# A change to a kernel

A Trainium2 kernel in raw Bass. Each change is traced through the code before it is run; then its result is given, and at the end why.

## The inputs

From the reference program:

~~~python
D_MODEL = 1024
BATCH = 1
SEQ = 256
DEPTH = 2
DEC_BATCH = 8
DEC_SEQ = 4
PAST_LEN = 1024
PAGE_SIZE = 128
HG_HEADS = 4
HG_DIM = 128
HG_WIDTH = HG_HEADS * HG_DIM
SSM_HEADS = 8
SSM_HEAD_DIM = 64
SSM_WIDTH = SSM_HEADS * SSM_HEAD_DIM
SSM_GROUPS = 2
SSM_STATE = 128
SSM_CONV = 4
SSM_CONV_DIM = SSM_WIDTH + 2 * SSM_GROUPS * SSM_STATE
ATT_WINDOWS = (128, 512, 2048)
ATT_DILATIONS = (1, 4, 16)
ATT_N_GROUPS = 3
ATT_HEADS = 4
ATT_HEAD_DIM = 64
ATT_WIDTH = ATT_HEADS * ATT_HEAD_DIM
ATT_KEYS = 128
ATT_BLOCK = 128
ATT_SCALE = ATT_HEAD_DIM ** -0.5
SCAN_CHUNK = 64
OFF_HG = 0
OFF_SSM = OFF_HG + 4 * HG_WIDTH
OFF_ATT = OFF_SSM + SSM_WIDTH + SSM_CONV_DIM + SSM_HEADS
OFF_GATE = OFF_ATT + ATT_N_GROUPS * 3 * ATT_WIDTH
N_IN = OFF_GATE + 3 * D_MODEL
D_FF = 11 * D_MODEL // 4
N_EXPERTS = 8
TOP_K = 2
D_FF_EXPERT = 7 * D_MODEL // 2
N_DENSE = (DEPTH + 1) // 2
N_MOE = DEPTH // 2
EPS = 1e-6
kernel_name = 'hybrid_hgrn2_ssd_dilated_decoder_step'
~~~

The reference program's inputs, by name, type and shape:

~~~text
x_prompt: float32 [1, 256, 1024]
x_sample: float32 [8, 4, 1024]
state_hgrn: float32 [2, 8, 4, 128, 128]
state_ssm: float32 [2, 8, 8, 64, 128]
state_conv: float32 [2, 8, 3, 1024]
cache_kv_w128: float32 [2, 8, 128, 2, 4, 64]
cache_kv_w512: float32 [2, 8, 512, 2, 4, 64]
cache_kv_w2048: float32 [2, 8, 1024, 2, 4, 64]
w_in: float32 [2, 1024, 8968]
mix_norm: float32 [2, 1024]
hgrn_lb_logits: float32 [2, 512]
hgrn_norm: float32 [2, 128]
ssm_conv_w: float32 [2, 4, 1024]
ssm_conv_b: float32 [2, 1024]
ssm_dt_bias: float32 [2, 8]
ssm_a_log: float32 [2, 8]
ssm_d: float32 [2, 8]
ssm_norm: float32 [2, 512]
att_q_norm: float32 [2, 3, 64]
att_k_norm: float32 [2, 3, 64]
w_out_hgrn: float32 [2, 512, 1024]
w_out_ssm: float32 [2, 512, 1024]
w_out_att: float32 [2, 256, 1024]
w_o: float32 [2, 1024, 1024]
ffn_norm: float32 [2, 1024]
w_ffn_up: float32 [1, 1024, 5632]
w_ffn_down: float32 [1, 2816, 1024]
w_router: float32 [1, 1024, 8]
w_moe_up: float32 [1, 8, 1024, 7168]
w_moe_down: float32 [1, 8, 3584, 1024]
~~~

## The kernel

This version passes the check below. Parts that the changes do not touch are left out, as marked.

~~~python
from contextlib import ExitStack
import concourse.bass as bass
from concourse import mybir
F32 = mybir.dt.float32
I32 = mybir.dt.int32
U32 = mybir.dt.uint32
ALU = mybir.AluOpType
ACT = mybir.ActivationFunctionType
AX = mybir.AxisListType
P = 128
D = 1024
KT = D // P
TP, DB, DS = 256, 8, 4
TS = DB * DS
T = TP + TS
DEPTH = 2
# ... lines 17 to 19 left out
TAIL = CONV - 1
NEXP = 8
# ... lines 22 to 32 left out
BLK = [(0, 128), (128, 128), (256, 32)]
LEVELS = [1, 2, 4, 8, 16, 32, 64, 128]
PADW = TAIL + TP
PADT = PADW + DB * (TAIL + DS)
CW = PADT - TAIL
SLAB = 2048
RING = 4
# ... lines 40 to 45 stand in the diff
NS_HG, NS_SSM, NS_AG, NS_OUT, NS_WO = 8, 6, 21, 5, 4
N_PROJ = 2 * (NS_HG + NS_SSM + NS_AG)
# ... lines 48 to 71 left out
def hybrid_decoder(nc, x_prompt, x_sample, state_hgrn, state_ssm, state_conv, cache_kv_w128, cache_kv_w512,
# ... lines 73 to 78 left out
    with ctx:
        def sb(name, shape, dt=F32):
            return ctx.enter_context(nc.sbuf_tensor(name, shape, dt))
        def sem(name):
            return ctx.enter_context(nc.semaphore(name))
        mem = sb("mem", [P, 18816 + 16384 + RING * SLAB])
        arena = mem[:, 0:18816]
        over = mem[:, 18816:18816 + 16384]
        ring = mem[:, 18816 + 16384:18816 + 16384 + RING * SLAB]
        slot = [ring[:, i * SLAB:(i + 1) * SLAB] for i in range(RING)]
        xT = sb("xT", [P, KT, T])
# ... lines 90 to 92 left out
        eslot = [mem[:, MOE0 + i * ESLAB:MOE0 + (i + 1) * ESLAB] for i in range(MRING)]
        def view(base, at, *shape):
            n = 1
            for s in shape:
                n *= s
            v = base[:, at:at + n]
            if len(shape) == 2:
                v = v.rearrange("p (a b) -> p a b", a=shape[0])
            elif len(shape) == 3:
                v = v.rearrange("p (a b c) -> p a b c", a=shape[0], b=shape[1])
            return v
# ... lines 104 to 156 left out
        whole = [view(arena, 4608, 9, 256), view(arena, 6912, 9, 256), view(hflat, 0, 9, 256),
                 view(arena, 11520, 9, 256), view(arena, 13824, 9, 256), view(arena, 16128, 9, 256)]
# ... lines 159 to 165 left out
        pT2 = view(arena, 9216 + 5 * P, 4, P)
        pTn = view(arena, 9216 + 9 * P, AG, P)
# ... lines 168 to 183 stand in the diff
        top = view(arena, 10008, 3, NEXP)
# ... lines 185 to 196 stand in the diff
        rounds = arena[0:1, 10832:10833].bitcast(I32)
        rstd = arena[:, 10836:10836 + T]
        assert 10836 + T <= MOE0
# ... lines 200 to 217 left out
        reset = sb("reset", [P, T])
# ... lines 219 to 225 stand in the diff
        hv = sb("hv", [SH, DEPTH, 3])
        wdt = sb("wdt", [P, KT, SH])
        dskip = sb("dskip", [P, DEPTH, 4])
# ... lines 229 to 232 left out
        bank = [ctx.enter_context(nc.psum_tensor(f"bank{i}", [P, 512], F32)) for i in range(8)]
        signals = {name: sem(name) for name in PER | FFN_PER}
        raised = dict.fromkeys(PER | FFN_PER, 0)
        def at(name, L, k=1):
            return signals[name], L * PER[name] + k
        def at_norm(name, L, which, k=1):
# ... lines 239 to 247 left out
        bank_filled = [sem(f"bank_filled{i}") for i in range(8)]
        bank_drained = [sem(f"bank_drained{i}") for i in range(8)]
        slab_in = [sem(f"slab_in{i}") for i in range(RING)]
        st_out = sem("st_out")
        ident_ready, consts_ready, vecs_in, x_in = map(sem, ("ident_ready", "consts_ready", "vecs_in", "x_in"))
        lb_ready, wdt_in, cstate_in, stored = map(sem, ("lb_ready", "wdt_in", "cstate_in", "stored"))
# ... lines 254 to 262 left out
        jobs, fills = {}, [0] * 8
        def job(key, b):
            assert key not in jobs, key
            jobs[key] = (b, fills[b])
            fills[b] += 1
# ... lines 268 to 400 left out
        for L in range(DEPTH):
            job(("vecs", L), 4)
        for L in range(DEPTH):
            job(("dskip", L), 4)
        for L in range(DEPTH):
            plan_mixer(L)
            if L == 0:
# ... lines 408 to 415 stand in the diff
        def drained(key):
            b, n = jobs[key]
            return bank_drained[b], n + 1
        def psum(key):
            return bank[jobs[key][0]]
# ... lines 421 to 462 left out
        for L in range(DEPTH):
            plan_slabs(L)
        first_slab = [0, NS_MIX + NS_DENSE]
        def slab(n, nr, w):
# ... lines 467 to 485 stand in the diff
            loop_raised[name] += 1
            return loop_signals[name], 1
        def expert(r, e):
            return r * NEXP + e
        def advance(eng, *names):
            for name in names:
                eng.sem_inc(loop_signals[name], LOOP[name])
        eslabs = []
        for part in ("A", "B"):
            steps = [(0, 2), (2, 2), (4, 2), (6, 2)] if part == "A" else [(0, 3), (3, 3), (6, 2)]
# ... lines 496 to 500 left out
        slab_here = [sem(f"slab_here{i}") for i in range(MRING)]
# ... lines 502 to 513 left out
        def _(sp):
# ... lines 515 to 524 left out
            def store(dst, src):
                sp.dma_start(dst, src).then_inc(stored, 16)
                stores[0] += 1
# ... lines 528 to 543 left out
            for L in range(DEPTH):
# ... lines 545 to 621 left out
                for g, dst in enumerate((p_kv128, p_kv512, p_kv2048)):
                    for b in range(2):
                        if g == 0 and b == 0:
                            continue
                        r = dst[L, 0].rearrange("w two h d -> w (two h d)")
                        store(r[(b * P if g else 0):(b * P if g else 0) + P, :], kvtok[:, b, g, :])
# ... lines 628 to 641 stand in the diff
                        if n >= MRING:
# ... lines 643 to 648 stand in the diff
                            w = 4 * (FA if kind[1] == "A" else FB)
# ... lines 650 to 660 stand in the diff
                sp.wait_ge(s0_in[i], 16 * 4 * DEPTH)
                sp.wait_ge(h0_in[i], 16 * 4 * DEPTH)
        @block.gpsimd
        def _(pool):
            count = [0]
            def step(ins):
                count[0] += 1
                ins.then_inc(pool_order, 1)
                pool.wait_ge(pool_order, count[0])
# ... lines 670 to 672 left out
            gp = nc.gpsimd
# ... lines 674 to 724 left out
            for L in range(DEPTH):
# ... lines 726 to 771 left out
                for m in range(KT):
                    for br in range(2):
# ... lines 774 to 779 stand in the diff
            opened = [0] * 8
            n_slab = [0]
            def open_bank(key):
                b, n = jobs[key]
                assert opened[b] == n, key
                opened[b] += 1
                if n > 0:
                    pe.wait_ge(bank_drained[b], n)
                return bank[b]
            def close_bank(ins, key):
                ins.then_inc(bank_filled[jobs[key][0]], 1)
            def put(out, lhsT, rhs, start=True, stop=True):
                return mm(out, lhsT, rhs, start=start, stop=stop, skip_group_check=True)
            def turn(out, in_):
                k, m = in_.shape
                if m == P:
                    return nc.tensor.transpose(out, in_, ident[0:k, 0:k])
                return put(out, in_, ident[0:k, 0:k])
# ... lines 798 to 836 left out
            def token_rows(key, src, blk, tiles, fourfold=True):
                t0, n = BLK[blk]
# ... lines 839 to 1279 left out
            def mixer(L):
# ... lines 1281 to 1333 left out
                        sample_heads(L, pair - 1)
# ... lines 1335 to 1340 stand in the diff
                    w = take_slab(KT, 256)
# ... lines 1342 to 1355 left out
            def router_tile(m):
                if m == 0:
                    pe.wait_ge(w_router_in, 16)
# ... lines 1359 to 1361 left out
                pe.wait_ge(router_x, m + 1)
# ... lines 1363 to 1367 left out
                pe.wait_ge(router_sq, m + 1)
# ... lines 1369 to 1373 left out
                for b, (t0, n) in enumerate(BLK):
                    key = ("htok", b, m // 4)
                    rows = open_bank(key) if m % 4 == 0 else psum(key)
# ... lines 1377 to 1379 left out
            def dense(L):
# ... lines 1381 to 1397 left out
                for m in range(KT):
                    acc = open_bank(("down", L, m))
                    for half in range(2):
                        w = take_slab(h, P)
                        for k in range(h):
                            if m == 0:
                                pe.wait_ge(*drained(("up", L, half * h + k, 1)))
# ... lines 1405 to 1417 left out
            pe.wait_ge(vecs_in, 16 * 14 * DEPTH)
            for L in range(DEPTH):
                acc = open_bank(("vecs", L))
                ins = turn(acc[:, 0:V_N], arena[0:V_N, 3 * D + P * L:3 * D + P * L + P])
                close_bank(ins, ("vecs", L))
            for L in range(DEPTH):
# ... lines 1424 to 1431 stand in the diff
                for c in range(b + 1):
                    rows = P if c < b else n
                    to = ones[0:P, 0:n] if c < b else causal[0:n, 0:n]
                    put(acc[0:n, 8 * b:8 * b + 8], to, chosen[0:rows, c, :], b == 0, False)
# ... lines 1436 to 1481 stand in the diff
                        kind, k0, nk = eslabs[n]
                        f = FA if kind[1] == "A" else FB
                        pe.wait_ge(*eslab_in(it, n))
                        w = eslab_view(n)
                        for i in range(nk):
                            k = k0 + i
                            strips = w[:, i, :].rearrange("p (j q c) -> p q j c", q=4, c=32)
# ... lines 1489 to 1495 stand in the diff
                        pe.wait_ge(*eslab_in(it, n))
                        w = eslab_view(n)
                        for i in range(4):
                            t = 4 * c + i
                            for b in range(TT):
                                for o in range(4):
                                    ins = put(bank[y_bank[b // 2]][32 * o:32 * o + 32, 256 * (b % 2):256 * (b % 2) + 256],
# ... lines 1503 to 1522 stand in the diff
                    for n in range(8, 11):
                        slab_product(n, gate_bank)
# ... lines 1525 to 1563 stand in the diff
            def step(ins):
                count[0] += 1
                ins.then_inc(act_order, 1)
                act.wait_ge(act_order, count[0])
# ... lines 1568 to 1573 left out
            def empty(ins, key):
                ins.then_inc(bank_drained[jobs[key][0]], 1)
                act.wait_ge(*drained(key))
            def fn(out, in_, f, **kw):
                return nc.scalar.activation(out, in_, f, **kw)
            def copy_out(out, key, src):
                act.wait_ge(*filled(key))
                empty(fn(out, src, ACT.Copy), key)
# ... lines 1582 to 1844 left out
            for L in range(DEPTH):
                vr = arena[:, 3 * D + P * L:3 * D + P * L + P]
                rows = [(V_MIX, mix_norm[L].rearrange("(a p) -> a p", p=P)),
# ... lines 1848 to 1866 left out
            for L in range(DEPTH):
# ... lines 1868 to 1871 left out
                empty(fn(vecs[:, L, V_SN:V_N], psum(key)[:, V_SN:V_N], ACT.Copy), key)
            for L in range(DEPTH):
# ... lines 1874 to 1884 stand in the diff
                ins.then_inc(router_sq, 1)
                act.wait_ge(router_sq, m + 1)
                if m == 5:
                    token_copies(0)
            step(fn(t_ln[:, 0:1], eps[:, :], ACT.Ln))
            key = ("sums", 0)
# ... lines 1891 to 1897 stand in the diff
            token_copies(1)
            act.wait_ge(top_apart, 1)
# ... lines 1900 to 1915 stand in the diff
                        ex, f, n = (exA, FA, done_after["gA"]) if part == "A" else (exB, FB, done_after["gB"])
                        act.wait_ge(*lat("m_slab", it, n))
# ... lines 1918 to 1938 stand in the diff
            ve = nc.vector
            def step(ins):
                count[0] += 1
                ins.then_inc(dve_order, 1)
                dve.wait_ge(dve_order, count[0])
# ... lines 1944 to 1946 left out
            def empty(ins, key):
                ins.then_inc(bank_drained[jobs[key][0]], 1)
                dve.wait_ge(*drained(key))
            def tt(out, a, b, op):
                return ve.tensor_tensor(out, a, b, op)
# ... lines 1952 to 1978 left out
            def hgrn_inputs(L):
# ... lines 1980 to 1998 left out
                dst = xpad[:, :, PADW:PADT].rearrange("p m (b c) -> p m b c", b=DB)[:, :, :, 0:TAIL]
# ... lines 2000 to 2279 left out
            def mixer(L):
# ... lines 2281 to 2343 left out
                    sample_heads(L, pair)
# ... lines 2345 to 2352 stand in the diff
                    say(tt(gates[:, m, :], gates[:, m, :], gates[:, 16 + m, :], ALU.add), "mixed_ready", L, m + 1)
                for m in range(KT):
# ... lines 2355 to 2363 left out
                    if L == DEPTH - 1:
                        g = V_FFN + m
                        ins = ve.tensor_scalar(hT[:, m, :], xT[:, m, :], vecs[:, L, g:g + 1], None, ALU.mult)
                        ins.then_inc(router_x, 1)
                        dve.wait_ge(router_x, m + 1)
# ... lines 2369 to 2484 left out
            step(tt(pick, iota[:, 0:NEXP].unsqueeze(1).unsqueeze(1).to_broadcast([P, 3, 2, NEXP]),
                    topf[:, :, 0:2].unsqueeze(3).to_broadcast([P, 3, 2, NEXP]), ALU.is_equal))
# ... lines 2487 to 2557 stand in the diff
                        ex, f, k0 = (exA, FA, 0) if part == "A" else (exB, FB, TT)
                        for b in range(TT):
                            x = ex[:, b, :]
                            dve.wait_ge(*lat("m_exp", it, k0 + b + 1))
                            sigmoid_times(x, x, bank[b][:, 0:f]).then_inc(*lup("m_gated"))
                    def hidden(part):
                        ex, f, k0 = (exA, FA, 0) if part == "A" else (exB, FB, TT)
                        dve.wait_ge(*lat("m_gated", it, k0 + TT))
                        dve.wait_ge(*lat("m_slab", it, done_after["u" + part]))
                        for b in range(TT):
                            halved(ex[:, b, :], ex[:, b, :], bank[3 + b][:, 0:f], ALU.mult).then_inc(*lup("m_hid"))
                        t0 = 0 if part == "A" else 4 * FA // P
                        for b in range(TT):
# ... lines 2571 to 2597 stand in the diff
        'cache_kv_w2048', 'w_in', 'mix_norm', 'hgrn_lb_logits', 'hgrn_norm', 'ssm_conv_w', 'ssm_conv_b',
# ... lines 2599 to 2604 left out
def kernel(**inputs):
# ... lines 2606 to 2611 left out
    for name in _INS:
        a = _np.ascontiguousarray(inputs[name])
        arrays[f"in_{name}_dram"] = a
        args.append(nc.dram_tensor(f"in_{name}_dram", a.shape, _mybir.dt.from_np(a.dtype), kind="ExternalInput").ap())
    for i, shape in enumerate(_OUTS):
        args.append(nc.dram_tensor(f"out_{i}_dram", shape, _mybir.dt.float32, kind="ExternalOutput").ap())
# ... lines 2618 to 2620 left out
~~~

## The check

Each version is built for the chip and then run in the instruction-level simulator with its race detector on. The run must end, and the outputs must be finite and agree with the reference within bounds. A version can fail by a data race, a semaphore race, a deadlock, NaN or inf, wrong values, a read of memory that it has not written, or a refusal by the build. The simulator fills memory that was never written with NaN and refuses most reads of bytes that still belong to an earlier tile.

## Change 1, to the kernel above

~~~diff
--- before.py
+++ after.py
@@ -40,6 +40,7 @@
 ESLAB = 4608
 MRING = 7
 CAP = 96
+OFF_END = 8192.0
 TT = CAP // 32
 FA, FB = 512, 384
 V_MIX, V_FFN, V_CW, V_CB, V_SN, V_HN, V_LB, V_QN, V_KN, V_N = 0, 8, 16, 48, 56, 60, 61, 65, 68, 71
@@ -168,16 +169,17 @@
         om = [view(over, 2304 + 512 * i, 2, 256) for i in range(2)]
         assert 14592 + AG * 4 * P == 16128 and NKEY + AG * P <= 1400
         qsq = yall[:, 4:8, :]
-        yrows = view(arena, 0, 3, D)
-        htok = view(arena, 6912, 3, D)
         xsq = view(arena, 4608, KT, T)
         hidT = view(arena, 0, TT, FE // P, 32)
-        PM_GAP = 10280 - 3456
-        Pm = [view(arena, 3456 + PM_GAP * i, 3, CAP) for i in range(2)]
-        Pm_pair = arena[:, 3456:3456 + 2 * PM_GAP].rearrange("p (e x) -> p e x", e=2)
-        Pc = view(arena, 3744, 3, TT, P)
-        Cm = view(arena, 4896, TT, T)
-        exB = view(arena, 5760, TT, FB)
+        hraw = view(arena, 3456, KT * CAP)
+        htok = view(arena, 6912, 3, D)
+        htokv = view(arena, 6912, 3, 4, KT * 32)
+        xrow = [xT[:, :, :].rearrange("p k t -> p (k t)")[:, D * b:D * b + D] for b in range(2)]
+        xrow.append(view(arena, 5888, D))
+        ylo = [eslot[0][:, 0:D], eslot[0][:, D:2 * D], eslot[1][:, 0:D]]
+        yhi = [eslot[0][:, 2 * D:3 * D], eslot[0][:, 3 * D:4 * D], eslot[1][:, D:2 * D]]
+        exB = view(arena, 4224, TT, FB)
+        assert 4224 + TT * FB <= 5888
         exA = view(hflat, 0, TT, FA)
         yb = view(hflat, TT * FA, TT, 256)
         lg = view(arena, 9984, 3, NEXP)
@@ -185,12 +187,16 @@
         topi = view(arena, 10032, 3, NEXP).bitcast(U32)
         topf = view(arena, 10056, 3, NEXP)
         chosen = view(arena, 10096, 3, NEXP)
-        comb = view(arena, 10120, 3, NEXP)
-        rank = view(arena, 10148, 3, NEXP)
-        rw = view(arena, 10176, 4, 3)
-        t_ln, t_rstd, t_root = (arena[:, 10192 + 4 * i:10195 + 4 * i] for i in range(3))
-        pick = view(arena, 10208, 3, 2, NEXP)
-        spread = view(arena, 10568, 3, NEXP)
+        rw = view(arena, 10120, 4, 3)
+        t_ln, t_rstd = (arena[:, 10132 + 4 * i:10135 + 4 * i] for i in range(2))
+        pick = view(arena, 10140, 3, 2, NEXP)
+        prod = view(arena, 10188, 3, 2, NEXP)
+        two = lambda i: view(arena, 10236 + 6 * i, 3, 2)
+        order2, first_slot, rank2, near, place, weight2, masked = (two(i) for i in range(7))
+        slot_row = two(7).bitcast(I32)
+        hi_7, hi_at = arena[:, 10284:10287], arena[:, 10287:10290]
+        slot_early, slot_late = arena[:, 10290:10293].bitcast(I32), arena[:, 10293:10296].bitcast(I32)
+        lo_a, lo_b = arena[:, 10296:10299], arena[:, 10299:10302]
         route = arena[:, 9984:10592]
         rcount = arena[0:1, 10764:10768]
         wr = view(arena, 10768, KT, NEXP)
@@ -219,7 +225,7 @@
         iota = sb("iota", [P, P])
         steps = sb("steps", [P, 5 * T])
         dts = steps[0:SH, :].rearrange("p (i t) -> p i t", i=5)
-        hg = [view(arena, 2688, KT, CAP), view(steps, 0, KT, CAP)]
+        hg = [view(arena, 2688, TT, KT, 32), view(steps, 0, TT, KT, 32)]
         kb_half = [v[0:64, 5:9, :] for v in whole] + [view(steps[0:64, :], 0, 4, 256), view(over[0:64, :], 1280, 4, 256)]
         vecs = sb("vecs", [P, DEPTH, V_N])
         lb = sb("lb", [P, DEPTH, 2, 4])
@@ -408,8 +414,8 @@
                 plan_dense(L)
         job(("rank", 0), 4)
         for b in range(3):
-            job(("y", b, 0), (0, 2, 0)[b])
-            job(("y", b, 1), (1, 7, 1)[b])
+            for k in range(2):
+                job(("xrow", b, k), ((5, 6), (7, 3), (0, 1))[b][k])
         def filled(key):
             b, n = jobs[key]
             return bank_filled[b], n + 1
@@ -467,19 +473,26 @@
             return slot[n % RING][:, 0:nr * w].rearrange("p (k n) -> p k n", k=nr)
         def tail4(v):
             return v.rearrange("p (b i) -> p b i", i=DS)
-        def load_rounds(eng):
+        xslots = nc.dram_tensor("xslots", (NEXP * CAP, D), F32).ap()
+        yslots = nc.dram_tensor("yslots", (NEXP * CAP, D), F32).ap()
+        def slots_of(v, e):
+            return [v[CAP * e:CAP * e + CAP, 256 * q:256 * q + 256].rearrange("(p b) c -> p b c", b=TT) for q in range(4)]
+        def load_rounds(eng, end):
             eng.wait_ge(rounds_ready, 1)
-            return eng.value_load(rounds, min_val=1, max_val=-(-T // CAP))
+            eng.reg_load(end, rounds)
         block = ctx.enter_context(nc.Block())
-        LOOP = dict(m_pick=1, m_sel=1, m_gathered=2, m_hg=4, m_turned=1, m_weights=TT, m_scattered=8, m_added=8,
-                    m_slab=21, m_exp=2 * TT, m_gated=2 * TT, m_hid=2 * TT, m_hidT=2 * TT, m_y=2)
+        LOOP = dict(m_hgT=1, m_slab=21, m_exp=2 * TT, m_gated=2 * TT, m_hid=2 * TT, m_hidT=2 * TT, m_y=2)
         loop_signals = {name: sem(name) for name in LOOP}
         loop_raised = dict.fromkeys(LOOP, 0)
-        (htok_zeroed, w_router_in, rounds_ready, rank_moved, dve_loop, top_apart, top_exp, chosen_ready, router_x,
-         router_sq, token_rstd) = map(
-            sem, ("htok_zeroed", "w_router_in", "rounds_ready", "rank_moved", "dve_loop", "top_apart", "top_exp",
-                  "chosen_ready", "router_x", "router_sq", "token_rstd"))
-        NDVE = 4 * NEXP + 7
+        (w_router_in, rounds_ready, dve_loop, top_apart, top_exp, chosen_ready, router_x, router_sq, token_rstd) = map(
+            sem, ("w_router_in", "rounds_ready", "dve_loop", "top_apart", "top_exp", "chosen_ready", "router_x",
+                  "router_sq", "token_rstd"))
+        (x_seeded, tok_half0, tok_half1, slots_ready, x_scattered, x_here, y_out, y_added, out_stored) = map(
+            sem, ("x_seeded", "tok_half0", "tok_half1", "slots_ready", "x_scattered", "x_here", "y_out", "y_added",
+                  "out_stored"))
+        lo_here = [sem(f"lo_here{b}") for b in range(3)]
+        hi_here = [sem(f"hi_here{b}") for b in range(3)]
+        NDVE = 9
         def lat(name, it, k):
             return loop_signals[name], (it + 1) * LOOP[name] + k
         def lup(name):
@@ -628,14 +641,17 @@
                 for g, dst in enumerate((s_kv128, s_kv512, s_kv2048)):
                     store(dst[L].rearrange("b i two h d -> (b i) (two h d)"), kvtok[0:TS, 2, g, :])
                 kv_out[L] = stores[0]
+                if L == 0:
+                    for i in range(3):
+                        sp.dma_start(xslots[TP * i:TP * i + TP, :], x_prompt[0]).then_inc(x_seeded, 16)
             weights_until(len(slabs) - 1)
             sp.wait_ge(*filled(("oT", DEPTH - 1)))
             sp.dma_start(wr, w_router[0].rearrange("(k p) e -> p k e", p=P)).then_inc(w_router_in, 16)
             weights_until(len(slabs))
             up_v = w_moe_up[0].rearrange("e (k p) n -> p e k n", p=P)
             down_v = w_moe_down[0].rearrange("e (k p) n -> p e k n", p=P)
-            nr = load_rounds(sp)
-            with sp.Fori(0, nr) as r:
+            end = sp.alloc_register("sp_rounds")
+            with sp.Fori(0, end) as r:
                 for e in range(NEXP):
                     it = expert(r, e)
                     for n, (kind, k0, nk) in enumerate(eslabs):
@@ -643,6 +659,8 @@
                             sp.wait_ge(*eslab_used(it, n - MRING))
                         else:
                             sp.wait_ge(*eslab_used(it - 1, n - MRING + len(eslabs)))
+                        if e == 0 and n == 4:
+                            sp.wait_ge(x_scattered, 96 * (r + 1))
                         if kind == "d":
                             src = down_v[:, e, k0:k0 + nk, :]
                         else:
@@ -650,11 +668,13 @@
                             col0 = (FE if kind[0] == "u" else 0) + (0 if kind[1] == "A" else 4 * FA)
                             src = up_v[:, e, k0:k0 + nk, col0:col0 + w]
                         sp.dma_start(eslab_view(n), src).then_inc(slab_here[n % MRING], 16)
-            for b, (t0, n) in enumerate(BLK):
-                dst = y_prompt[0, t0:t0 + n, :] if t0 < TP else y_sample.rearrange("b i d -> (b i) d")
-                for k in range(2):
-                    sp.wait_ge(*drained(("y", b, k)))
-                store(dst, yrows[0:n, b, :])
+                    if e == 1:
+                        load_rounds(sp, end)
+                for b, (t0, n) in enumerate(BLK):
+                    dst = y_prompt[0, t0:t0 + n, :] if t0 < TP else y_sample.rearrange("b i d -> (b i) d")
+                    sp.wait_ge(y_added, 6 * r + 4 + b)
+                    sp.dma_start(dst, xrow[b][0:n, :]).then_inc(out_stored, 16)
+                sp.wait_ge(out_stored, 48 * (r + 1))
             sp.wait_ge(stored, 16 * stores[0])
             sp.wait_ge(st_out, 16 * 2 * DEPTH)
             for i in range(2):
@@ -774,6 +794,36 @@
                         pool.wait_ge(*drained(("out", L, br, m)))
                     say(gp.tensor_tensor(gates[:, m, :], gates[:, m, :], gates[:, 8 + m, :], ALU.add),
                         "two_summed", L, m + 1)
+            def put_rows(dst, slots, src):
+                return gp.indirect_dma_start(dst, bass.IndirectOffsetOnAxis(ap=slots, axis=0), src, None,
+                                             bounds_check=NEXP * CAP - 1, oob_is_err=False)
+            def get_rows(dst, slots, src):
+                return gp.indirect_dma_start(dst, None, src, bass.IndirectOffsetOnAxis(ap=slots, axis=0),
+                                             bounds_check=NEXP * CAP - 1, oob_is_err=False)
+            pool.wait_ge(token_rstd, 1)
+            pool.wait_ge(tok_half0, 3)
+            for b, (t0, n) in enumerate(BLK):
+                half = htokv[0:n, b, :, 0:P]
+                step(gp.tensor_tensor(half, half, t_rstd[0:n, b:b + 1].unsqueeze(2).to_broadcast([n, 4, P]), ALU.mult))
+            pool.wait_ge(tok_half1, 3)
+            pool.wait_ge(x_seeded, 48)
+            end = pool.alloc_register("pool_rounds")
+            with pool.Fori(0, end) as r:
+                pool.wait_ge(slots_ready, r + 1)
+                for b, (t0, n) in enumerate(BLK):
+                    for k in range(2):
+                        put_rows(xslots, slot_row[0:n, b, k:k + 1], htok[0:n, b, :]).then_inc(x_scattered, 16)
+                load_rounds(pool, end)
+                last = expert(r, NEXP - 1)
+                pool.wait_ge(y_out, 64 * last)
+                for b, (t0, n) in enumerate(BLK):
+                    if b != 1:
+                        pool.wait_ge(*lat("m_slab", last, 15 + b // 2))
+                    get_rows(ylo[b][0:n, :], slot_row[0:n, b, 0:1], yslots).then_inc(lo_here[b], 16)
+                    get_rows(yhi[b][0:n, :], slot_early[0:n, b:b + 1], yslots).then_inc(hi_here[b], 16)
+                pool.wait_ge(y_out, 64 * last + 64)
+                for b, (t0, n) in enumerate(BLK):
+                    get_rows(yhi[b][0:n, :], slot_late[0:n, b:b + 1], yslots).then_inc(hi_here[b], 16)
         @block.tensor
         def _(pe):
             mm = nc.tensor.matmul
@@ -1335,6 +1385,8 @@
                 sample_heads(L, 3)
                 pe.wait_ge(*drained(("att_o", L, 1)))
                 pe.wait_ge(*drained(("oT", L)))
+                if L == DEPTH - 1:
+                    pe.sem_inc(loop_signals["m_slab"], 16)
                 n_slab[0] += 4
                 proj_slab(L, [("out", L, 2, m) for m in range(KT)], 2, yall[:, 8:10, :])
                 for s in range(NS_WO):
@@ -1424,8 +1476,17 @@
                 mixer(L)
                 if L == 0:
                     dense(L)
+            def turn_rows(b):
+                t0, n = BLK[b]
+                for k in range(2):
+                    acc = open_bank(("xrow", b, k))
+                    for i in range(4):
+                        ins = turn(acc[0:n, P * i:P * i + P], xT[:, 4 * k + i, t0:t0 + n])
+                    close_bank(ins, ("xrow", b, k))
             pe.wait_ge(*drained(("wo", 1, KT - 1)))
-            advance(pe, "m_slab")
+            pe.sem_inc(loop_signals["m_slab"], LOOP["m_slab"] - 16)
+            turn_rows(0)
+            turn_rows(1)
             acc = open_bank(("rank", 0))
             pe.wait_ge(chosen_ready, 1)
             for b, (t0, n) in enumerate(BLK):
@@ -1436,46 +1497,15 @@
             for b, (t0, n) in enumerate(BLK):
                 ins = put(acc[0:1, 32:32 + NEXP], ones[0:n, 0:1], chosen[0:n, b, :], False, b == 2)
             close_bank(ins, ("rank", 0))
-            for k in range(6):
-                pe.wait_ge(*drained(("htok", k // 2, k % 2)))
+            turn_rows(2)
+            for b in range(3):
+                for k in range(2):
+                    pe.wait_ge(*drained(("xrow", b, k)))
+            pe.wait_ge(*drained(("htok", 2, 1)))
             pe.wait_ge(*drained(("rank", 0)))
-            advance(pe, "m_gathered", "m_turned", "m_scattered")
             gate_bank, up_bank, y_bank = (0, 1, 2), (3, 4, 5), (6, 7)
-            nr = load_rounds(pe)
-            def gather(it, banks, m0):
-                for i in range(2 * len(banks)):
-                    m = m0 + i
-                    acc = bank[banks[i // 2]][:, 2 * CAP * (i % 2):2 * CAP * (i % 2) + 2 * CAP]
-                    for b in range(3):
-                        ins = put(acc.rearrange("p (e c) -> p e c", e=2), htok[:, b, P * m:P * m + P],
-                                  Pm_pair[:, :, CAP * b:CAP * b + CAP], b == 0, b == 2)
-                    if i % 2:
-                        ins.then_inc(*lup("m_gathered"))
-            def gather_most(it):
-                pe.wait_ge(*lat("m_pick", it, 2))
-                pe.wait_ge(*lat("m_gated", it, 0))
-                gather(it, (0, 1, 2), 0)
-            def gather_rest(it):
-                pe.wait_ge(*lat("m_hg", it, 2))
-                gather(it, (0,), 6)
-            scatter_bank = up_bank + y_bank[0:1]
-            def scatter(it, j):
-                if j == 0:
-                    pe.wait_ge(*lat("m_weights", it, TT))
-                    pe.wait_ge(*lat("m_hid", it, 2 * TT))
-                    pe.wait_ge(*lat("m_y", it, 2))
-                for b in range(TT):
-                    for q in range(4):
-                        if j == 1 and b == 0:
-                            pe.wait_ge(*lat("m_added", it, q + 1))
-                        r = slice(32 * q, 32 * q + 32)
-                        ins = put(bank[scatter_bank[q]][:, 0:T], yb[r, b, P * j:P * j + P], Cm[r, b, :],
-                                  b == 0, b == TT - 1)
-                        if b == TT - 1:
-                            ins.then_inc(*lup("m_scattered"))
-            with pe.Fori(0, nr) as r:
-                gather_most(expert(r, 0))
-                gather_rest(expert(r, 0))
+            end = pe.alloc_register("pe_rounds")
+            with pe.Fori(0, end) as r:
                 for e in range(NEXP):
                     it = expert(r, e)
                     def slab_product(n, out):
@@ -1489,7 +1519,7 @@
                             for b in range(TT):
                                 for q in range(4):
                                     acc = bank[out[b]][32 * q:32 * q + 32, 0:f].rearrange("t (j c) -> t j c", c=32)
-                                    ins = put(acc, hg[e % 2][:, k, 32 * b:32 * b + 32], strips[:, q], k == 0, k == KT - 1)
+                                    ins = put(acc, hg[e % 2][:, b, k, :], strips[:, q], k == 0, k == KT - 1)
                         ins.then_inc(*lup("m_slab"))
                     def slab_down(n):
                         c = eslabs[n][1] // 4
@@ -1503,20 +1533,11 @@
                                               hidT[:, b, t, :], w[:, i, 256 * o:256 * o + 256],
                                               t == 0 and b % 2 == 0, t == 27)
                         ins.then_inc(*lup("m_slab"))
-                    if e % 2 == 0:
-                        pe.wait_ge(*lat("m_hg", it, 8))
+                    pe.wait_ge(*lat("m_hgT", it, 1))
+                    pe.wait_ge(*lat("m_gated", it - 1, 2 * TT))
                     for n in range(4):
                         slab_product(n, gate_bank)
-                        if n < 2 and e > 0:
-                            scatter(it - 1, n)
-                        if n == 2:
-                            pe.wait_ge(*lat("m_sel", it, 1))
-                            for b in range(TT):
-                                pe.wait_ge(*lat("m_added", it - 1, 5 + b))
-                                for tb, (t0, nt) in enumerate(BLK):
-                                    ins = turn(bank[up_bank[b]][:, t0:t0 + nt], Pc[0:nt, tb, b, :])
-                            ins.then_inc(*lup("m_turned"))
-                    pe.wait_ge(*lat("m_weights", it, TT))
+                    pe.wait_ge(*lat("m_hid", it - 1, 2 * TT))
                     for n in range(4, 8):
                         slab_product(n, up_bank)
                     pe.wait_ge(*lat("m_gated", it, TT))
@@ -1525,39 +1546,14 @@
                     pe.wait_ge(*lat("m_hid", it, TT))
                     for n in range(11, 14):
                         slab_product(n, up_bank)
-                    pe.wait_ge(*lat("m_added", it - 1, 8))
+                    pe.wait_ge(*lat("m_y", it - 1, 2))
                     pe.wait_ge(*lat("m_hidT", it, TT))
                     for n in range(14, 21):
                         slab_down(n)
-                        if n == 15 and e % 2 and e < NEXP - 1:
-                            gather_most(it + 1)
-                        if n == 18 and e % 2 and e < NEXP - 1:
-                            gather_rest(it + 1)
                         if n == 17:
                             pe.wait_ge(*lat("m_hidT", it, 2 * TT))
-                last = expert(r, NEXP - 1)
-                scatter(last, 0)
-                scatter(last, 1)
-            def turn_out(b, tiles):
-                t0, n = BLK[b]
-                for m in tiles:
-                    c = P * (m % 4)
-                    ins = turn(psum(("y", b, m // 4))[0:n, c:c + P], xT[:, m, t0:t0 + n])
-                    if m == 3:
-                        close_bank(ins, ("y", b, 0))
-                if tiles[-1] == KT - 1:
-                    close_bank(ins, ("y", b, 1))
-            pe.wait_ge(*lat("m_added", expert(nr - 1, NEXP - 1), 4))
-            for b in range(2):
-                for k in range(2):
-                    open_bank(("y", b, k))
-                turn_out(b, range(0, KT, 2))
-            pe.wait_ge(*lat("m_added", expert(nr - 1, NEXP - 1), 8))
-            for b in range(2):
-                turn_out(b, range(1, KT, 2))
-            for k in range(2):
-                open_bank(("y", 2, k))
-            turn_out(2, range(KT))
+                    if e == 0:
+                        load_rounds(pe, end)
         @block.scalar
         def _(act):
             count = [0]
@@ -1874,11 +1870,21 @@
                 mixer(L)
                 if L == 0:
                     dense(L)
-            act.wait_ge(htok_zeroed, 1)
             def token_copies(half):
                 for b, (t0, n) in enumerate(BLK):
                     key = ("htok", b, half)
-                    copy_out(htok[0:n, b, 512 * half:512 * half + 512], key, psum(key)[0:n, :])
+                    act.wait_ge(*filled(key))
+                    out = htokv[0:n, b, :, P * half:P * half + P].rearrange("t g (k f) -> t k g f", k=4)
+                    src = psum(key)[0:n, :].rearrange("t (k g f) -> t k g f", k=4, g=4)
+                    if half:
+                        ins = fn(out, src, ACT.Copy, scale=t_rstd[0:n, b:b + 1])
+                        ins.then_inc(tok_half1, 1)
+                        act.wait_ge(tok_half1, b + 1)
+                    else:
+                        ins = fn(out, src, ACT.Copy)
+                        ins.then_inc(tok_half0, 1)
+                        act.wait_ge(tok_half0, b + 1)
+                    act.sem_inc(bank_drained[jobs[key][0]], 1)
             for m in range(KT):
                 act.wait_ge(*drained(("wo", 1, m)))
                 ins = fn(xsq[:, m, :], xT[:, m, :], ACT.Square)
@@ -1891,7 +1897,6 @@
             act.wait_ge(*filled(key))
             step(fn(t_ln[:, 0:2], psum(key)[:, 0:2], ACT.Ln, scale=1.0 / D, bias=eps[:, :]))
             empty(fn(t_ln[0:TS, 2:3], psum(key)[0:TS, 2:3], ACT.Ln, scale=1.0 / D, bias=eps[0:TS, :]), key)
-            step(fn(t_root, t_ln, ACT.Exp, scale=0.5))
             ins = fn(t_rstd, t_ln, ACT.Exp, scale=-0.5)
             ins.then_inc(token_rstd, 1)
             act.wait_ge(token_rstd, 1)
@@ -1900,16 +1905,23 @@
             ins = fn(rw[:, 0, :], rw[:, 0, :], ACT.Exp)
             ins.then_inc(top_exp, 1)
             act.wait_ge(top_exp, 1)
-            advance(act, "m_hg", "m_exp", "m_y")
-            nr = load_rounds(act)
-            def gathered_out(it):
-                for i in range(4):
-                    act.wait_ge(*lat("m_gathered", it, i + 1))
-                    src = bank[i % 3][:, 0:4 * CAP].rearrange("p (m e c) -> p m e c", m=2, e=2)
-                    for x in range(2):
-                        fn(hg[x][:, 2 * i:2 * i + 2, :], src[:, :, x, :], ACT.Copy).then_inc(*lup("m_hg"))
-            with act.Fori(0, nr) as r:
-                gathered_out(expert(r, 0))
+            act.wait_ge(*filled(("xrow", 2, 1)))
+            for b, (t0, n) in enumerate(BLK):
+                for k in range(2):
+                    key = ("xrow", b, k)
+                    copy_out(xrow[b][0:n, 512 * k:512 * k + 512], key, psum(key)[0:n, :])
+            advance(act, "m_exp", "m_y")
+            end = act.alloc_register("act_rounds")
+            def load_rows(e):
+                for q, src in enumerate(slots_of(xslots, e)):
+                    act.dma_start(hraw[32 * q:32 * q + 32, :].rearrange("p (b c) -> p b c", b=TT), src).then_inc(x_here, 16)
+            def store_rows(e):
+                for q, dst in enumerate(slots_of(yslots, e)):
+                    act.dma_start(dst, yb[32 * q:32 * q + 32, :, :]).then_inc(y_out, 16)
+            with act.Fori(0, end) as r:
+                act.wait_ge(x_scattered, 96 * (r + 1))
+                act.wait_ge(*lat("m_hgT", expert(r, 0) - 1, 1))
+                load_rows(0)
                 for e in range(NEXP):
                     it = expert(r, e)
                     def gate_exp(part):
@@ -1918,21 +1930,20 @@
                         act.wait_ge(*lat("m_hidT", it - 1, TT if part == "A" else 2 * TT))
                         for b in range(TT):
                             fn(ex[:, b, :], bank[b][:, 0:f], ACT.Tanh, scale=0.5).then_inc(*lup("m_exp"))
-                    act.wait_ge(*lat("m_turned", it, 1))
-                    for b in range(TT):
-                        fn(Cm[:, b, :], bank[3 + b][:, 0:T], ACT.Copy).then_inc(*lup("m_weights"))
+                    if e < NEXP - 1:
+                        act.wait_ge(*lat("m_hgT", it, 1))
+                        load_rows(e + 1)
                     gate_exp("A")
                     gate_exp("B")
-                    if e % 2 and e < NEXP - 1:
-                        gathered_out(it + 1)
-                    act.wait_ge(*lat("m_scattered", it - 1, 8))
+                    if e == 0:
+                        load_rounds(act, end)
                     act.wait_ge(*lat("m_slab", it, done_after["d"]))
                     yf = yb.rearrange("p b n -> p (b n)")
                     fn(yf[:, 0:512], bank[6][:, :], ACT.Copy).then_inc(*lup("m_y"))
                     fn(yf[:, 512:768], bank[7][:, 0:256], ACT.Copy).then_inc(*lup("m_y"))
-            for b, (t0, n) in enumerate(BLK):
-                key = ("y", b, 0)
-                copy_out(yrows[0:n, b, 0:512], key, psum(key)[0:n, :])
+                    act.wait_ge(*lat("m_y", it, 2))
+                    store_rows(e)
+                    act.wait_ge(y_out, 64 * it + 64)
         @block.vector
         def _(dve):
             count = [0]
@@ -2345,8 +2356,6 @@
                 sample_output(L)
                 if L == DEPTH - 1:
                     step(ve.memset(route, 0.0))
-                    ve.memset(htok[:, 2, :], 0.0).then_inc(htok_zeroed, 1)
-                    dve.wait_ge(htok_zeroed, 1)
                 for m in range(KT):
                     gated(2, m)
                     dve.wait_ge(*at("two_summed", L, m + 1))
@@ -2487,71 +2496,73 @@
             ins = tt(chosen, pick[:, :, 0, :], pick[:, :, 1, :], ALU.add)
             ins.then_inc(chosen_ready, 1)
             dve.wait_ge(chosen_ready, 1)
+            step(tt(order2[:, :, 0], topf[:, :, 0], topf[:, :, 1], ALU.min))
+            step(tt(order2[:, :, 1], topf[:, :, 0], topf[:, :, 1], ALU.max))
+            step(tt(pick, iota[:, 0:NEXP].unsqueeze(1).unsqueeze(1).to_broadcast([P, 3, 2, NEXP]),
+                    order2.unsqueeze(3).to_broadcast([P, 3, 2, NEXP]), ALU.is_equal))
+            step(ve.tensor_scalar(first_slot, order2, float(CAP), OFF_END - 1, ALU.mult, ALU.add))
+            step(ve.tensor_scalar(hi_7, order2[:, :, 1], float(NEXP - 1), OFF_END, ALU.is_equal, ALU.mult))
             e1, den, p1, p2 = (rw[:, i, :] for i in range(4))
             step(tt(e1, top[:, :, 1], top[:, :, 0], ALU.subtract))
             dve.wait_ge(token_rstd, 1)
             ins = tt(e1, e1, t_rstd, ALU.mult)
             ins.then_inc(top_apart, 1)
             dve.wait_ge(top_apart, 1)
-            for i in range(2):
-                step(ve.memset(Pm[i][:, 2, :], 0.0))
+            def to_slots(step, done):
+                step(ve.tensor_scalar(near, rank2, 1.0, None, ALU.is_ge))
+                step(ve.scalar_tensor_tensor(near, rank2, float(CAP), near, ALU.is_le, ALU.mult))
+                step(tt(place, rank2, first_slot, ALU.add))
+                step(ve.scalar_tensor_tensor(slot_row, near, -OFF_END, place, ALU.mult, ALU.add))
+                step(tt(hi_at, place[:, :, 1], hi_7, ALU.add))
+                step(ve.scalar_tensor_tensor(slot_early, near[:, :, 1], -OFF_END, hi_at, ALU.mult, ALU.add))
+                step(ve.scalar_tensor_tensor(hi_at, place[:, :, 1], OFF_END, hi_7, ALU.add, ALU.subtract))
+                ins = ve.scalar_tensor_tensor(slot_late, near[:, :, 1], -OFF_END, hi_at, ALU.mult, ALU.add)
+                ins.then_inc(slots_ready, 1)
+                dve.wait_ge(slots_ready, done)
             key = ("rank", 0)
             dve.wait_ge(*filled(key))
-            step(tt(rank[:, 0:2, :], psum(key)[:, 0:16].rearrange("p (b e) -> p b e", b=2), chosen[:, 0:2, :], ALU.mult))
-            step(tt(rank[0:TS, 2, :], psum(key)[0:TS, 16:24], chosen[0:TS, 2, :], ALU.mult))
+            step(tt(prod[:, 0:2], psum(key)[:, 0:16].rearrange("p (b e) -> p b e", b=2).unsqueeze(2)
+                    .to_broadcast([P, 2, 2, NEXP]), pick[:, 0:2], ALU.mult))
+            step(tt(prod[0:TS, 2], psum(key)[0:TS, 16:24].unsqueeze(1).to_broadcast([TS, 2, NEXP]), pick[0:TS, 2], ALU.mult))
+            step(ve.tensor_reduce(rank2, prod, AX.X, ALU.add))
+            to_slots(step, 1)
             empty(ve.tensor_reduce(rcount[:, 0:1], psum(key)[0:1, 32:32 + NEXP], AX.X, ALU.max), key)
             step(ve.tensor_scalar(rcount[:, 1:2], rcount[:, 0:1], float(CAP), 1.0, ALU.is_gt, ALU.add))
             step(ve.scalar_tensor_tensor(rcount[:, 2:3], rcount[:, 0:1], 2.0 * CAP, rcount[:, 1:2], ALU.is_gt, ALU.add))
             ins = ve.tensor_copy(rounds, rcount[:, 2:3])
             ins.then_inc(rounds_ready, 1)
             dve.wait_ge(rounds_ready, 1)
-            advance(dve, "m_pick", "m_sel", "m_weights", "m_gated", "m_hid", "m_hidT", "m_added")
-            nr = load_rounds(dve)
-            def add_scattered(it):
-                for j in range(2):
-                    for q in range(4):
-                        m = 2 * q + j
-                        dve.wait_ge(*lat("m_scattered", it, 4 * j + q + 1))
-                        tt(xT[:, m, :], xT[:, m, :], bank[3 + q][:, 0:T], ALU.add).then_inc(*lup("m_added"))
-            with dve.Fori(0, nr) as r:
+            dve.wait_ge(top_exp, 1)
+            step(ve.tensor_scalar(den, e1, 1.0, None, ALU.add))
+            step(ve.reciprocal(p1, den))
+            step(tt(p2, p1, e1, ALU.mult))
+            step(tt(lo_a, topf[:, :, 0], topf[:, :, 1], ALU.is_lt))
+            step(tt(lo_b, topf[:, :, 0], topf[:, :, 1], ALU.is_gt))
+            step(tt(e1, lo_a, p1, ALU.mult))
+            step(tt(den, lo_b, p2, ALU.mult))
+            step(tt(weight2[:, :, 0], e1, den, ALU.add))
+            step(tt(e1, lo_b, p1, ALU.mult))
+            step(tt(den, lo_a, p2, ALU.mult))
+            step(tt(weight2[:, :, 1], e1, den, ALU.add))
+            for b in range(3):
+                dve.wait_ge(*drained(("xrow", b, 1)))
+            advance(dve, "m_hgT", "m_gated", "m_hid", "m_hidT")
+            end = dve.alloc_register("dve_rounds")
+            def add_expert(r, b, k, rows):
+                n = BLK[b][1]
+                ve.scalar_tensor_tensor(xrow[b][0:n, :], rows[b][0:n, :], masked[0:n, b, k:k + 1], xrow[b][0:n, :],
+                                        ALU.mult, ALU.add).then_inc(y_added, 1)
+            with dve.Fori(0, end) as r:
                 order = [0]
                 def lstep(ins):
                     order[0] += 1
                     ins.then_inc(dve_loop, 1)
                     dve.wait_ge(dve_loop, r * NDVE + order[0])
-                def weights():
-                    dve.wait_ge(top_exp, 1)
-                    lstep(ve.tensor_scalar(den, e1, 1.0, None, ALU.add))
-                    lstep(ve.reciprocal(den, den))
-                    lstep(tt(p1, den, t_root, ALU.mult))
-                    lstep(tt(p2, p1, e1, ALU.mult))
-                    lstep(tt(comb, pick[:, :, 0, :], p1.unsqueeze(2).to_broadcast([P, 3, NEXP]), ALU.mult))
-                    lstep(tt(spread, pick[:, :, 1, :], p2.unsqueeze(2).to_broadcast([P, 3, NEXP]), ALU.mult))
-                    lstep(tt(comb, comb, spread, ALU.add))
-                def pick_slots(it, e):
-                    for b, (t0, n) in enumerate(BLK):
-                        ins = ve.tensor_scalar(Pm[e % 2][0:n, b, :], iota[0:n, 1:CAP + 1], rank[0:n, b, e:e + 1],
-                                               t_rstd[0:n, b:b + 1], ALU.is_equal, ALU.mult)
-                        if b < 2:
-                            lstep(ins)
-                    ins.then_inc(*lup("m_pick"))
-                    dve.wait_ge(*lat("m_pick", it, 1))
-                def pick_pair(it, e):
-                    dve.wait_ge(*lat("m_gathered", it - 1, 2))
-                    pick_slots(it, e)
-                    pick_slots(it + 1, e + 1)
-                def weigh_slots(it, e):
-                    dve.wait_ge(*lat("m_turned", it - 1, 1))
-                    for b, (t0, n) in enumerate(BLK):
-                        ins = ve.tensor_scalar(Pc[0:n, b, :, :].rearrange("p b (q t) -> p b q t", q=4),
-                                               Pm[e % 2][0:n, b, :].rearrange("p (b t) -> p b t", b=TT).unsqueeze(2)
-                                               .to_broadcast([n, TT, 4, 32]), comb[0:n, b, e:e + 1], None, ALU.mult)
-                        if b < 2:
-                            lstep(ins)
-                    ins.then_inc(*lup("m_sel"))
-                pick_pair(expert(r, 0), 0)
-                weights()
-                weigh_slots(expert(r, 0), 0)
+                def turn_expert(it, e):
+                    dve.wait_ge(x_here, 64 * (it + 1))
+                    ve.transpose(hg[e % 2].rearrange("p b k t -> p (b k t)"), hraw).then_inc(*lup("m_hgT"))
+                turn_expert(expert(r, 0), 0)
+                lstep(tt(masked, weight2, near, ALU.mult))
                 for e in range(NEXP):
                     it = expert(r, e)
                     def gate(part):
@@ -2571,27 +2582,24 @@
                             dve.wait_ge(*lat("m_hid", it, k0 + b + 1))
                             ve.transpose(hidT[:, b, t0:t0 + f // 32, :].rearrange("p j t -> p (j t)"), ex[:, b, :]
                                          ).then_inc(*lup("m_hidT"))
-                    if e > 0:
-                        add_scattered(it - 1)
                     gate("A")
-                    if e % 2 and e < NEXP - 1:
-                        pick_pair(it + 1, e + 1)
                     if e < NEXP - 1:
-                        weigh_slots(it + 1, e + 1)
+                        turn_expert(it + 1, e + 1)
                     hidden("A")
                     gate("B")
                     hidden("B")
+                    if e == 0:
+                        load_rounds(dve, end)
+                for b in range(3):
+                    dve.wait_ge(lo_here[b], 16 * (r + 1))
+                    add_expert(r, b, 0, ylo)
+                for b in range(3):
+                    dve.wait_ge(hi_here[b], 32 * (r + 1))
+                    dve.wait_ge(y_added, 6 * r + b + 1)
+                    add_expert(r, b, 1, yhi)
+                lstep(ve.tensor_scalar(rank2, rank2, float(-CAP), None, ALU.add))
+                to_slots(lstep, r + 2)
                 assert order[0] == NDVE, order
-                add_scattered(expert(r, NEXP - 1))
-                dve.wait_ge(*lat("m_sel", expert(r, NEXP - 1), 1))
-                for b, (t0, n) in enumerate(BLK):
-                    ve.tensor_scalar(rank[0:n, b, :], rank[0:n, b, :], float(-CAP), None, ALU.add
-                                     ).then_inc(rank_moved, 1)
-                dve.wait_ge(rank_moved, r * 3 + 3)
-            for b, (t0, n) in enumerate(BLK):
-                key = ("y", b, 1)
-                dve.wait_ge(*filled(key))
-                empty(ve.tensor_copy(yrows[0:n, b, 512:1024], psum(key)[0:n, :]), key)
         assert raised == {k: DEPTH * v for k, v in PER.items()} | FFN_PER, raised
         assert loop_raised == {k: NEXP * v for k, v in LOOP.items()}, loop_raised
 _INS = ['x_prompt', 'x_sample', 'state_hgrn', 'state_ssm', 'state_conv', 'cache_kv_w128', 'cache_kv_w512',
~~~

### Trace

1. Hunks in order.
   - Constants: `OFF_END = 8192.0`.
   - Views: `hraw`, `htokv`, `xrow`, `ylo`/`yhi` in expert slots 0 and 1, a moved `exB`, a new route layout, and `hg` as `(TT, KT, 32)`.
   - Jobs: `("y",..)` becomes `("xrow",b,k)` on banks 5,6,7,3,0,1.
   - Helpers: DRAM `xslots`/`yslots`, `load_rounds` into a register, a smaller `LOOP`, new semaphores, `NDVE = 9`.
   - sp: seeds `xslots`, starts the expert loop early, stores y each round.
   - pool: scales half 0, scatters, gathers.
   - PE: 16 early `m_slab` counts, `turn_rows`, gather/scatter matmuls removed.
   - act: permuted token copies, `xrow` copies, row loads and stores.
   - DVE: slot arithmetic, `turn_expert`, `add_expert`.

2. Space. `hidT` is arena 0..2688, `hg[0]` 2688..3456, `hraw` 3456..4224, `exB` 4224..5376, `xrow[2]` 5888..6912, `htok` 6912..9984. The route views run without overlap: `rw` 10120..10132, `pick` 10140..10188, `prod` 10188..10236, the eight `two(i)` 10236..10284, `lo_b` to 10302, under 10592. `ve.memset(route, 0.0)` writes them first. `xrow[2]` and `exB` lie on `xsq`; act passes `filled(("sums",0))` first. If the seven slots end at mem's end 43392, MOE0 is 11136, which fits `10836 + T <= MOE0`. Disjoint.

3. Can `xrow[0..1]` overwrite `xT` while it is read? Act first does `act.wait_ge(*filled(("xrow", 2, 1)))`, the last PE transpose. `router_x` and `router_sq` closed the DVE and act reads.

4. Bank order. `rank` alone takes bank 4 among the late jobs; each xrow job has its own bank. PE fills rows 0 and 1, rank, rows 2; act drains the rows after `top_apart`, which DVE raises before waiting for rank. No cycle. The 32-row turns write disjoint columns with start set; by the Trainium skill's PSUM page this clears bits, not data, and no group here continues.

5. Slot arithmetic. Expert e, rank 1: `first_slot` = 96e+8191, `place` = 96e+8192, and `near`=1 gives 96e. Rank 96 gives 96e+95. Rank 97 stays above 767 and is skipped. In round 2, rank 97 becomes 1; rank 1 becomes -95, whose place is still above 767. For e=7, `hi_7`=8192 pushes `slot_early` out and brings `slot_late` in; for lower e the reverse. The float values are exact integers.

6. Weights. `p1`=1/(1+e1), `p2`=p1·e1. With index 0 lower, `lo_a`=1, so low gets p1 and high p2. `t_root` formerly cancelled the rstd carried by `Pm`; the rows now come from unscaled `yslots`, so its removal agrees.

7. Layout. Feature 128k+32g+f goes to column 256g+32k+f of `htokv`. `hraw[32q+p]` takes row 3p+b, columns 256q. The 32×32 transpose gives `hg[32q+f,b,k,p]`, feature 128k+32q+f on its partition: what `put(acc, hg[e % 2][:, b, k, :], ...)` contracts. `yb[32q+p,b,:]` holds output columns 256q, and `store_rows` returns them to row 3p+b. Half 1 is scaled by act, half 0 by pool after `tok_half0` reaches 3. Consistent.

8. Semaphores, it=0. Act waits `m_hgT`≥1, met by DVE's advance, and loads expert 0 (64). DVE waits `x_here`≥64 and raises `m_hgT` to 2, which PE and the next load need. PE waits `m_gated`≥6 and `m_hid`≥6, the advances. Middle it=3: `x_here`≥256, `m_hgT`≥5, one expert's loads in flight. Last it=7: `y_out` reaches 512. `turn_expert` runs 8 times per round, so `loop_raised` holds; `lstep` counts 1+1+7=9.

9. Removed PE waits. Gate banks keep `m_gated` of it-1, up banks `m_hid` of it-1, y banks `m_y` of it-1. DVE rewrites `hg[(e+1)%2]` after `gate("A")`, whose `m_exp` follows this expert's gate slabs, hence after it-1's matmuls. `yb` is kept until `act.wait_ge(y_out, 64 * it + 64)`.

10. Gathers into slots 0 and 1. `lat("m_slab", last, 15)` means slab 14 is finished (slot 0); 16 means slab 15 (slot 1). Next round's slabs wait on `out_stored` 48(r+1), after the adds. Skipped rows keep down-slab weights, 4096 finite columns, multiplied by `masked`=0. No NaN.

11. Do two DMAs race? The skill's DMA page says DMAs on one queue are not ordered. The early and late gathers both name `yhi[b]`; DVE waits for both with `hi_here` 32(r+1). By step 5, each row is written by at most one; rows with an out-of-range index are skipped. The six scatters likewise hit distinct slots, one per (expert, rank). During expert 7's store, low and early gathers read only experts 0..6, complete at `y_out` 448. Byte for byte nothing overlaps; a detector treating indirect APs as whole ranges would object.

12. Round change. `slot_row` is rewritten after `lo_here` and `hi_here`; scatters ended before `x_here`. `xslots` is rewritten after all row loads. sp's stores read `xrow` until `out_stored`, without which no next expert weights arrive, so the next add is later. The unwritten slots of `xslots` were seeded by 3×256=768 rows, awaited by `x_seeded` 48.

13. Early weights. PE's 16 admits only slabs 0 and 1 (waits 15 and 16). PE has waited for `drained(("oT", L))` and the last `att_o`, sp for `filled(oT)`. The placement of `yall` and `kvtok` is left out, so freedom of those two slots cannot be settled.

14. Loop bounds. `end` is allocated and not loaded before `Fori(0, end)`; `load_rounds` runs inside each body. A bound tested at entry would read an unset register; tested only at the back edge, it is loaded in time on all five engines. `rounds` is at least 1, so a bottom test fits. The printed lines do not show where the test stands.

15. Forecast: no printed line gives a definite fault. The riskiest new access is the pair of `yhi` gathers, closed by the disjoint indices of `slot_early`/`slot_late` and `dve.wait_ge(hi_here[b], 32 * (r + 1))`. Remaining risks are the detector's view of indirect DMAs, the early slots and the loop test. A pass is expected.

Verdict before the run: it passes the check (chance of passing: 66 in 100).

### Result

The version failed with a data race.

~~~text
RaceCondition: Single-core race (core 0)
WRITE(mem) without proper synchronization with prior op WRITE(mem) that updates hi_here0 to 16, but this WRITE only waited on hi_here0 >= 0. Both are SDMA packets (numbered per (queue, engine) ring, over the whole run, in the order their producers registered them): prior is packets on SWDGE queue 0 (qPoolDynamic) engines 0,1,2,3,4,5,6,7,8,9,10,11,12,13,14,15 (#7 on engine 0); current is packets on SWDGE queue 0 (qPoolDynamic) engines 0,1,2,3,4,5,6,7,8,9,10,11,12,13,14,15 (#12 on engine 0): same ring (engine 0), but no packet from #7 up to (not including) #12 carries DMB or WB, and a bit on the [cut]
Prior Instruction I-1769 :  PL DMACopy out=[dt.float32@mem_set+13184:[[43392, 128], [1, 1024]]] in=[dt.float32@yslots_set:[[1024, 768], [1, 1024]], dt.int32@mem_set+10290:[[43392, 128], [1, 1]], R[Pool_val_767_1767]] queue=qPoolDynamic mode=Copy oob_is_err=False cce_op=AluOpType.bypass single_packet=False ant_dge_precooked=False  update:S[hi_here0]+=16
Current Instruction I-1790 :  PL DMACopy out=[dt.float32@mem_set+13184:[[43392, 128], [1, 1024]]] in=[dt.float32@yslots_set:[[1024, 768], [1, 1024]], dt.int32@mem_set+10293:[[43392, 128], [1, 1]], R[Pool_val_767_1788]] queue=qPoolDynamic mode=Copy oob_is_err=False cce_op=AluOpType.bypass single_packet=False ant_dge_precooked=False  update:S[hi_here0]+=16
~~~

## Trying a fix

Step 11 names this pair. I-1769 is the `slot_early` gather (`mem` 10290) and I-1790 the `slot_late` one (10293), both into `yhi[0]`, 13184. Pool waited `hi_here0` >= 0. It needs that semaphore's early 16 before each late gather; the excerpt is cut.

~~~diff
--- before.py
+++ after.py
@@ -824,4 +824,5 @@
                 pool.wait_ge(y_out, 64 * last + 64)
                 for b, (t0, n) in enumerate(BLK):
+                    pool.wait_ge(hi_here[b], 32 * r + 16)
                     get_rows(yhi[b][0:n, :], slot_late[0:n, b:b + 1], yslots).then_inc(hi_here[b], 16)
         @block.tensor
~~~

Round r starts with `hi_here[b]` at 32r, the early gather brings 32r+16, and only then can the late gather write. DVE still waits for 32(r+1), and the next early gather waits for `slots_ready` after that, so no count is borrowed and no cycle forms. The scatters and the last expert's store come before I-1790 without a report. Later adds, stores or final values may still hide a fault, but none is visible. Chance of passing: 82 in 100.

The patched version passed the check.

The pass confirms that a full early count before each late gather removes the report, and that no second fault hid behind it in the simulator; the patched version was not run on a chip. The patch cures the fault with a true ordering of the two writers, and keeps the change whole. It gives up the overlap of each late gather with its early one. The six scatters into `xslots` still have no waits between them; their distinct slots passed.

## Why change 1 failed

The deciding rule is the Trainium skill's, on its DMA page: two DMAs through one engine are not ordered, and only the full completion count says that the first one's data has landed. The waits on PE's slabs and on the expert stores count other work.

Before the change no gather wrote these bytes; the expert slots held only weights that sp loaded. DVE added each expert's result to `xT` from PSUM, behind `m_scattered`.

Harm on a chip is not shown: the arithmetic puts at most one of the two indices in bounds per row, so the written bytes are disjoint if rows out of range are skipped.

The trace in hindsight. Step 11 found the pair: "Byte for byte nothing overlaps; a detector treating indirect APs as whole ranges would object." The objection it foresaw is the one that came; the error was to take the disjoint indices and DVE's wait as enough for the check. The forecast of a pass relied on a detector that counts only the rows transferred, although steps 11 and 15 named the other reading as a risk. In `get_rows` the indirection is on the source; `yhi[b][0:n, :]` is a plain SBUF destination, equal in both calls. That was visible before the run, as was the DMA-page rule that step 11 itself quoted.

DVE's wait for 32 protects the reader, not the second writer. Step 15 repeated the error by naming the disjoint indices and that wait as the closing lines.

The index arithmetic of step 5 recounts correctly. The loop bound of step 14 is unchanged in the patched version, which ran to the end in the simulator; that settles nothing for a chip.

To carry over. When two DMAs write one SBUF tile, gathers with complementary indices included, look for a wait on the first one's full count that comes before the second is issued. Disjoint indices and a later reader's wait for both do not order the two writes for the race detector.
